# A change to a kernel

A Trainium2 kernel in raw Bass. Each change is traced through the code before it is run; then its result is given, and at the end why.

## The inputs

From the reference program:

~~~python
D_MODEL = 1024
BATCH = 1
SEQ = 1024
DEPTH = 1
D_MIX = D_MODEL
D_POOL = D_MIX // 2
POOL_WINDOWS = (2, 4, 8, 16)
N_POOL_GROUPS = len(POOL_WINDOWS)
POOL_GROUP = D_POOL // N_POOL_GROUPS
HEAD_DIM = 64
D_ATTN = D_MIX - D_POOL
N_HEADS = D_ATTN // HEAD_DIM
N_KV_HEADS = 2
GQA_GROUP = N_HEADS // N_KV_HEADS
D_KV = N_KV_HEADS * HEAD_DIM
WINDOW = 128
BLOCK = 128
IN_WIDTHS = (D_POOL, D_POOL, D_ATTN, D_KV, D_KV, D_ATTN)
D_IN = sum(IN_WIDTHS)
EPS = 1e-6
NEG_INF = -1e30
CHUNK = 64
Q_BLOCK = 128
H_FOX = 8
H_CHK = 8
W_FOX = H_FOX * HEAD_DIM
W_CHK = H_CHK * HEAD_DIM
LEFT_CHUNKS = 8
MAX_REL = 128
N_REL = 2 * MAX_REL + 1
N_BRANCH = 2
D_FF = 4 * D_MODEL
NEG = -1e30
N_IN = 3 * W_FOX + H_FOX + 3 * W_CHK + N_BRANCH * D_MODEL
SPLITS = tuple(np.cumsum([W_FOX, W_FOX, W_FOX, H_FOX, W_CHK, W_CHK, W_CHK]).tolist())
_drawn_inputs = setup_inputs
def setup_inputs(seed=0):
    out = dict(first_inputs(seed))
    for name, value in second_inputs(seed + 1).items():
        if name != "x":
            out[name + "_2"] = value
    return out
def setup_inputs(seed=0):
    import zlib
    import numpy as np
    out = dict(_drawn_inputs(seed))
    spreads = {}
    factors = {'attn_sinks': 5.432,
     'norm1_2': 8.0,
     'rel_bias_2': 3.264,
     'norm2_2': 3.597,
     'final_norm_2': 2.673}
    for name, (base, spread) in spreads.items():
        noise = np.random.default_rng([zlib.crc32(name.encode()), seed]).standard_normal(out[name].shape)
        drawn = base * np.exp(spread * noise) if base else spread * noise
        out[name] = __import__('jax').numpy.asarray(drawn.astype(out[name].dtype))
    for name, factor in factors.items():
        out[name] = (out[name] * factor).astype(out[name].dtype)
    return out
~~~

## The kernel

This version passes the check below. Parts that the changes do not touch are left out, as marked.

~~~python
import concourse.bass as bass
from concourse import mybir
from contextlib import ExitStack
F32 = mybir.dt.float32
F32R = mybir.dt.float32r
ALU = mybir.AluOpType
ACT = mybir.ActivationFunctionType
EPS = 1e-6
NEG = -1e30
BIG = 3.0e38
H = 512
ROUNDS = 4
# ... lines 13 to 22 stand in the diff
    def __init__(self, plan, engine, name, urgency, unit=1, slack=0):
        self.engine, self.name, self.urgency, self.unit = engine, name, urgency, unit
        self.slack = slack
        self.steps = []
        self.sem = plan.scope.enter_context(plan.nc.semaphore(name))
        plan.streams.append(self)
    def __call__(self, cost, emit, *after):
        flat, todo = [], list(after)
        while todo:
            a = todo.pop(0)
            if isinstance(a, (list, tuple)):
                todo = list(a) + todo
            elif a is not None:
                flat.append(a)
        s = Step(self, self.unit * (len(self.steps) + 1), cost, emit, flat)
        self.steps.append(s)
        return s
class Plan:
# ... lines 41 to 43 left out
    def merge(self):
        steps = [s for st in self.streams for s in st.steps]
        for s in steps:
            s.late = s.urgency
        best = None
        for n in range(ROUNDS):
            queues = self.forward(n > 0)
            end = max(s.done for s in steps if s.stream.unit == 1)
            if best is None or end < best[0]:
# ... lines 53 to 55 left out
    def backward(self, queues, end):
        users = {}
        last = {}
        for e, q in queues.items():
            for i, s in enumerate(q):
                users.setdefault(s, [])
                if i + 1 < len(q) and e == "tensor":
                    users[s].append((q[i + 1], 0))
                elif s.value < s.stream.unit * len(s.stream.steps):
                    users[s].append((s.stream.steps[s.value // s.stream.unit], 0))
                for d in s.after:
                    users.setdefault(d, []).append((s, delay(d.stream.engine, e) + s.stream.slack))
        for s in sorted(users, key=lambda s: -s.begin):
            done = min([u.late - gap for u, gap in users[s]], default=end)
            s.late = done - (s.cost + 2500 if s.stream.unit == 16 else s.cost)
    def forward(self, ranked):
        queues = {e: [] for e in ("tensor", "vector", "scalar", "gpsimd", "sync")}
        free = dict.fromkeys(queues, 0.0)
        by = {e: [s for s in self.streams if s.engine == e] for e in queues}
        at = {s.name: 0 for s in self.streams}
        wire = port = 0.0
        left = sum(len(s.steps) for s in self.streams)
        for s in self.streams:
            for st in s.steps:
                st.begin = st.done = None
        while left:
            best = None
            for e, streams in by.items():
                mine = None
                for s in streams:
                    i = at[s.name]
# ... lines 87 to 93 stand in the diff
                        t = max(t, d.done + delay(d.stream.engine, e) + s.slack)
                    if st.shared:
                        t = max(t, port - 130)
                    rank = st.late if ranked else st.urgency
                    if mine is None or (t, rank) < mine[:2]:
                        mine = (t, rank, s.name, st, s)
                if mine and (best is None or mine[0] < best[0]):
                    best = (mine[0], e, mine[3], mine[4])
            if best is None:
                stuck = [(s.name, at[s.name], [(d.stream.name, d.value) for d in s.steps[at[s.name]].after
                                               if d.done is None])
                         for s in self.streams if at[s.name] < len(s.steps)]
                raise ValueError("no step can begin: %r" % stuck[:12])
            t, e, st, s = best
            st.begin = t
            if st.shared:
                port = t + st.cost
            if s.unit == 16:
                wire = max(wire, t + 1600) + st.cost
                st.done = wire + 900
                free[e] = t + 430
            else:
                st.done = t + st.cost
                free[e] = st.done
            at[s.name] += 1
            queues[e].append(st)
            left -= 1
        return queues
    def emit(self, engine, queue):
        seen = {}
        for st in queue:
            for d in st.after:
                if seen.get(d.stream.name, 0) < d.value:
                    engine.wait_ge(d.stream.sem, d.value)
                    seen[d.stream.name] = d.value
            st.emit(engine).then_inc(st.stream.sem, st.stream.unit)
def delay(source, sink):
    return 260 if sink == "tensor" else 200 if source == "tensor" or source == sink else 140
class Ring:
    def __init__(self, n):
        self.n, self.next, self.users = n, 0, [[] for _ in range(n)]
    def take(self):
        i = self.next % self.n
        self.next += 1
        old, self.users[i] = self.users[i], []
        return i, old
    def free(self, i, *steps):
        self.users[i] = [s for s in steps if s is not None]
# ... lines 142 to 145 left out
def act(n):
    return 95 + 0.83 * n
def dve_shared(n):
    return Shared(75 + 1.04 * n)
# ... lines 150 to 155 left out
def two_block_kernel(nc, xt, w1, wo1, w2, wfa, wba, wbb, wo2, wup, wdn, poolw, vec, alibi, relb,
# ... lines 157 to 159 left out
    oad = nc.dram_tensor("oa_scratch", (4, 128, 1024), F32, kind="Internal").ap()
    obd = nc.dram_tensor("ob_scratch", (4, 128, 1024), F32, kind="Internal").ap()
    gd = nc.dram_tensor("gate_scratch", (16, 128, 1024), F32, kind="Internal").ap()
    cd = nc.dram_tensor("c_scratch", (64, 128), F32, kind="Internal").ap()
    x2d = nc.dram_tensor("x2_scratch", (2, 128, 8, H), F32, kind="Internal").ap()
    fd = nc.dram_tensor("f_scratch", (7, 128, 14, H), F32, kind="Internal").ap()
    fsd = nc.dram_tensor("fs_scratch", (2, 128, 4, H), F32, kind="Internal").ap()
    with ExitStack() as scope:
# ... lines 168 to 170 left out
        def region(*groups):
            size = 0
            for g in groups:
                with ExitStack() as st:
                    total = 0
                    for name, shape, dt in g:
# ... lines 177 to 180 left out
                        named[name] = sb(st, name, shape, dt)
                size = max(size, total)
            sb(scope, "hold_%d" % len(holds), [128, size // 4], F32)
            holds.append(size)
# ... lines 185 to 188 left out
        region([("Hh", [128, 2, 8, H], F32R)])
        region([("Hl", [128, 2, 8, H], F32R)])
        Hh, Hl = named["Hh"], named["Hl"]
        Wh = sb(scope, "Wh", [128, 2, 1024], F32R)
        Wl = sb(scope, "Wl", [128, 2, 1024], F32R)
        Wr = sb(scope, "Wr", [128, 3, 1024])
        region([("xa", [128, 2, 8, H], F32)],
# ... lines 196 to 226 left out
        T = named
        xa, C, y, xb, xe = T["xa"], T["C"], T["y"], T["xb"], T["xe"]
        acc, hb = T["acc"], T["hb"]
        def ps(name):
            return scope.enter_context(nc.psum_tensor(name, [128, H], F32))
# ... lines 232 to 251 left out
        a_w = Stream(P, "scalar", "act_weights", 5)
# ... lines 253 to 261 left out
        v_w = Stream(P, "vector", "dve_weights", 5)
# ... lines 263 to 265 left out
        d_w = [Stream(P, "sync", "dma_w%d" % i, 2, 16) for i in range(3)]
        d_x = [Stream(P, "sync", "dma_x%d" % i, 1, 16) for i in range(8)]
# ... lines 268 to 271 left out
        def dma(stream, dst, src, kb, *after):
            return stream(kb * 1024 / 360.0, lambda e: e.dma_start(dst, src), *after)
        def once(name, dst, src, kb, *after, urgency=1):
            return dma(Stream(P, "sync", name, urgency, 16), dst, src, kb, *after)
        raw_ring, w_ring = Ring(3), Ring(2)
        on_pool = [False]
        def split(src, dst_hi, dst_lo, waits, *loads_after, rows=1):
            r, old = raw_ring.take()
            dst = Wr[:, r, :] if rows == 1 else Wr[:, r, :].rearrange("p (n c) -> p n c", n=rows)
            ld = dma(d_w[r], dst, src, 512, old, *loads_after)
            hi = a_w(act(1024), lambda e: e.copy(dst_hi, Wr[:, r, :]), ld, waits)
            sub = g_w if on_pool[0] else v_w
            lo = sub(pool2(1024) if on_pool[0] else dve_shared(1024), lambda e: e.tensor_tensor(
                dst_lo, Wr[:, r, :], dst_hi.bitcast(F32), ALU.subtract), hi, waits)
            raw_ring.free(r, hi, lo)
            return hi, lo
        def weights(src, rows=1):
            w, old = w_ring.take()
            hi, lo = split(src, Wh[:, w, :], Wl[:, w, :], old, rows=rows)
            return w, hi, lo
        def mm_group(out_ap, terms, waits, cost):
            n = len(terms)
            last = None
            for i in range(0, n, 4):
                part = terms[i:i + 4]
                def emit(e, part=part, i=i):
                    for j, (st, mv, _) in enumerate(part):
                        m = e.matmul(out_ap, st, mv, start=(i + j == 0), stop=(i + j == n - 1))
                    return m
                need = [s for t in part for s in t[2]]
                last = pe(cost * len(part), emit, waits if i == 0 else None, need)
            return last
        def product(wslot, hi, lo, kcount, koff, mh, ml, ready, n=H):
            d, old = d_ring.take()
            wh = lambda k: Wh[:, wslot, (koff + k) * 128:(koff + k + 1) * 128]
            wl = lambda k: Wl[:, wslot, (koff + k) * 128:(koff + k + 1) * 128]
            ks = k_order if kcount == 8 else range(kcount)
            terms = [(wh(k), mh(k), ready(k)[0:1] + [hi]) for k in ks]
            terms += [(wh(k), ml(k), ready(k)) for k in ks]
            terms += [(wl(k), mh(k), [lo]) for k in ks]
            return d, mm_group(DB[d][:, 0:n], terms, old, 227 * n // H)
        k_order = list(range(8))
        h_ready = [[None] * 8 for _ in range(2)]
        h_users = [None, None]
        def proj(job, half):
            w, hi, lo = job
            d, t = product(w, hi, lo, 8, 0, lambda k: Hh[:, half, k, :], lambda k: Hl[:, half, k, :],
                           lambda k: h_ready[half][k])
# ... lines 320 to 322 left out
        def flush():
            while later:
                later.pop(0)[1]()
        def run_jobs(order, evac):
            for src, key, halves in order:
                job = weights(src)
                for half in halves:
                    d, t = proj(job, half)
                    w_ring.free(job[0], t)
                    for x in later:
                        x[0] -= 1
                    while later and later[0][0] <= 0:
                        later.pop(0)[1]()
                    f = evac(key, half, d, t)
                    if f:
                        later.append(list(f))
        def split_to(hi_ap, lo_ap, src, n, waits, after, pool_lo):
            hi = a_norm(act(n), lambda e: e.copy(hi_ap, src), after, waits)
            lo = (g_w if pool_lo else v_nlo)(pool2(n) if pool_lo else dve_shared(n), lambda e: e.tensor_tensor(
                lo_ap, src, hi_ap.bitcast(F32), ALU.subtract), hi, after)
            return hi, lo
        c_ld = once("dma_cst", cst[:, :], consts[:, 0:256], 128, urgency=0)
# ... lines 345 to 351 stand in the diff
        vt_free = [warm]
        s_ring.free(0, warm)
        mhalf = g_n(300, lambda e: e.memset(sm[:, 12:16], -0.5))
        ms_t = sb(scope, "ms_t", [128, 8])
        rs_t = sb(scope, "rs_t", [128, 8])
        acc_free = [[], []]
        hb_ring = Ring(3)
        every = slice(0, H)
        def squares(half, k, src, ready, cs=every, add=None):
            part, x, n = acc[:, half, cs], src[:, half, k, cs], cs.stop - cs.start
            if k == 0:
                s = a_sq(act(n), lambda e: e.activation(part, x, ACT.Square), ready, acc_free[half])
            else:
                i, old = hb_ring.take()
                s = a_sq(act(n), lambda e: e.activation(hb[:, i, cs], x, ACT.Square), ready, old)
                s = (add or v_sq)((pool2 if add else dve_shared)(n), lambda e: e.tensor_tensor(
                    part, part, hb[:, i, cs], ALU.add), s, acc_free[half])
                hb_ring.free(i, s)
            acc_free[half] = [s]
        def rstd(half, cs=every, bank=PV, old=None, extra=None):
            old = pv_ring.take()[1] if old is None else old
# ... lines 373 to 379 left out
            a = pe_norm((b1 - b0) * 112 + 350, sums, acc_free[half], old, c_ld)
# ... lines 381 to 391 left out
            return f
        def to_h(half, k, src, gcol, rs, waits):
            i, old = hb_ring.take()
            a = v_norm(dve(H) + 50, lambda e: e.scalar_tensor_tensor(
                hb[:, i, :], src[:, half, k, :], vc[:, gcol + k:gcol + k + 1], PV[:, :], ALU.mult, ALU.mult),
                rs, old, norm_in, loaded)
            hi = a_norm(act(H), lambda e: e.copy(Hh[:, half, k, :], hb[:, i, :]), a, waits)
            lo = v_nlo(dve_shared(H), lambda e: e.tensor_tensor(Hl[:, half, k, :], hb[:, i, :],
                                                          Hh[:, half, k, :].bitcast(F32), ALU.subtract), hi, waits)
            hb_ring.free(i, hi, lo)
            h_ready[half][k] = [hi, lo]
            return a, lo
        norm_in = []
        xl = [[None] * 4 for _ in range(2)]
        d_x[0].urgency = 0
        for i in range(3):
            d_w[i].urgency = 2 * i + 1
# ... lines 409 to 416 stand in the diff
        v_x = [Stream(P, "vector", "dve_x%d" % i, 4 * i) for i in range(2)]
        hb_ring = Ring(2)
        for half in range(2):
# ... lines 420 to 429 stand in the diff
            rs = rstd(half)
            rsb_ready[half] = a_norm(act(H), lambda e, half=half: e.copy(rsb[:, half, :], PV[:, :]), rs)
            pv_ring.free(0, rsb_ready[half])
        norm1_end = [lo] + rsb_ready
        v_sq.urgency = 0
        hb_ring = Ring(4)
        def scaled(half, d, t):
            return v_ev(dve(H), lambda e: e.tensor_tensor(DB[d][:, :], DB[d][:, :], rsb[:, half, :], ALU.mult), t,
                        rsb_ready[half])
        def cols(half):
            return slice(half * H, half * H + H)
        def q_evac(QQ, half, d, t, waits):
            cs, bank = cols(half), DB[d]
            h0 = a_ev(act(H), lambda e: e.activation(QQ(0)[0:64, cs], bank[0:64, :], ACT.Copy, scale=0.125), t, waits)
            h1 = a_ev(act(H), lambda e: e.activation(QQ(1)[64:128, cs], bank[64:128, :], ACT.Copy, scale=0.125), t)
            l0 = v_ev(dve(H), lambda e: e.scalar_tensor_tensor(
                QQ(0)[64:128, cs], bank[0:64, :], 0.125, QQ(0)[0:64, cs].bitcast(F32), ALU.mult, ALU.subtract), h1)
            l1 = v_ev(dve(H), lambda e: e.scalar_tensor_tensor(
                QQ(1)[0:64, cs], bank[64:128, :], 0.125, QQ(1)[64:128, cs].bitcast(F32), ALU.mult, ALU.subtract), h1)
            d_ring.free(d, l1)
            return [h1, l1]
        def k_evac(K, kset, half, d, t, waits):
            cs, bank = cols(half), DB[d]
            r = [slice(0, 64), slice(64, 128)]
            for h in range(2):
                hi = a_ev(act(H), lambda e, h=h: e.copy(K[r[h], h, 0, cs], bank[r[h], :]), t, waits)
            ends = [hi]
            for h in range(2):
                lo = v_ev(dve(H), lambda e, h=h: e.tensor_tensor(
                    K[r[h], h, 1, cs], bank[r[h], :], K[r[h], h, 0, cs].bitcast(F32), ALU.subtract), hi)
                ends.append(lo)
                ends.append(dma(d_k[kset][half][h], K[r[1 - h], h, :, cs].bitcast(F32), K[r[h], h, :, cs].bitcast(F32),
# ... lines 462 to 464 left out
        def v_copy(d, t, scale=None):
            if scale is not None:
                a = v_ev(dve(H), lambda e: e.tensor_tensor(vt[:, :], DB[d][:, :], rsb[:, scale, :], ALU.mult), t,
                         rsb_ready[scale], vt_free[0])
            else:
                a = a_ev(act(H), lambda e: e.copy(vt[:, :], DB[d][:, :]), t, vt_free[0])
            d_ring.free(d, a)
            return a
        def v_evac(V, half, ready, waits):
            d, old = d_ring.take()
# ... lines 475 to 482 left out
            hi = a_ev(act(H), lambda e: e.copy(dst[:, :, :, 0:64], src), t, waits)
            lo = v_ev(dve(H), lambda e: e.tensor_tensor(dst[:, :, :, 64:128], src,
                                                        dst[:, :, :, 0:64].bitcast(F32), ALU.subtract), hi, waits)
# ... lines 486 to 488 left out
        al = once("dma_alibi", alb[:, :, :], alibi, 1024, xl[1][3])
# ... lines 490 to 495 left out
        def swa_front(qt, b):
# ... lines 497 to 499 left out
            si, sold = s_ring.take()
            pi, pold = spr.take()
# ... lines 502 to 504 left out
            def qk(e):
                for hh in range(2):
                    o = S[si][:, hh * 256 + lo_col:hh * 256 + 256]
                    q = QQs[:, qt % 3, hh, b * 128:b * 128 + 128]
                    ks = slice(b * 128 + 128 - n, b * 128 + 128)
                    e.matmul(o, q, Ks[:, g, 0, ks], start=True, stop=False)
                    m = e.matmul(o, q, Ks[:, g, 1, ks], start=False, stop=True)
# ... lines 512 to 521 left out
            for hh in range(2):
                ex = a_exp(act_exp(n), lambda e, hh=hh: e.activation(
                    SPv[:, hh, lo_col:256], SPv[:, hh, lo_col:256], ACT.Exp, bias=nm[:, hh:hh + 1], scale=-1.0,
# ... lines 525 to 528 left out
            nr = [v_nrm(dve2(n), lambda e: e.tensor_scalar(
                      SPv[:, 0, lo_col:256], SPv[:, 0, lo_col:256], ri[:, 0:1], None, ALU.mult), rc),
                  a_nrm(act(n) + 60, lambda e: e.activation(
                      SPv[:, 1, lo_col:256], SPv[:, 1, lo_col:256], ACT.Copy, scale=ri[:, 1:2]), rc)]
            return (qt, b, pi, nr)
        def swa_back(row):
# ... lines 535 to 537 left out
            ti, told = t_ring.take()
            xi, xold = ptr.take()
# ... lines 540 to 550 left out
            hi = a_pt(act(n), lambda e: e.copy(ph[:, lo_col:H], TB[ti][:, lo_col:H]), t, xold, norm1_end)
            lo = v_pt(dve(n), lambda e: e.tensor_tensor(pl[:, lo_col:H], TB[ti][:, lo_col:H],
                                                        ph[:, lo_col:H].bitcast(F32), ALU.subtract), hi, xold)
            t_ring.free(ti, lo)
            _, pvold = pv_ring.take()
            def pv(e):
                todo = [(kb, p) for kb in kbs for p in (ph, pl)]
                for i, (kb, p) in enumerate(todo):
# ... lines 559 to 563 left out
            for hh in range(2):
                ct = C[hh * 64:hh * 64 + 64, half, 4 + qt, (b % 4) * 128:(b % 4) * 128 + 128]
                c = a_o(act(128), lambda e, hh=hh, ct=ct: e.copy(ct, PV[64:128, hh * 128:hh * 128 + 128]), p, norm1_end)
# ... lines 567 to 578 left out
        def silu2(d, t):
            i, old = tg_ring.take()
            a = a_ev(act(H), lambda e: e.activation(tg[:, i, :], DB[d][:, :], ACT.Tanh, scale=0.5), t, old)
# ... lines 582 to 589 left out
        def ev1(key, half, d, t):
            kind, i = key
# ... lines 592 to 603 left out
            elif kind == "ag":
                s, st = silu2(d, t)
                ct = C[:, half, 4 + i, :]
                f = v_ev(dve_shared(H), lambda e: e.scalar_tensor_tensor(ct, ct, 0.5, tg[:, s, :], ALU.mult, ALU.mult),
                         st, o_done[i, half])
                tg_ring.free(s, f)
                c_done[half, 4 + i] = f
            elif kind == "u":
# ... lines 612 to 618 left out
                cp = v_ev(dve(H), lambda e: e.tensor_tensor(into, DB[d][:, :], rsb[:, half, :], ALU.mult), t,
# ... lines 620 to 624 left out
                for lv in range(g + 1):
                    dst, sh = bufs[lv % 2], 1 << lv
                    off2 = off + sh
                    last = v_ev(dve_shared(528 - off2), lambda e, dst=dst, src=src, off2=off2, off=off, sh=sh:
# ... lines 629 to 632 left out
                if half == 0:
                    m = v_ev(90, lambda e: e.tensor_tensor(pt[:, 0:16], src[:, 16:32], rcp[:, g, :], ALU.mult), waits, rc_ld)
                    v_ev(90, lambda e: e.tensor_tensor(pt[:, 0:16], pt[:, 0:16], uu[:, 16:32], ALU.subtract), m)
                    f = v_ev(dve_shared(496), lambda e: e.scalar_tensor_tensor(
                        pt[:, 16:H], src[:, 32:528], 1.0 / w, uu[:, 32:528], ALU.mult, ALU.subtract), last)
                else:
                    f = v_ev(dve_shared(H), lambda e: e.scalar_tensor_tensor(
                        pt, src[:, 16:528], 1.0 / w, uu[:, 16:528], ALU.mult, ALU.subtract), waits)
# ... lines 641 to 645 left out
        def pool_mix(g, half, s, st):
                m, old = d_ring.take()
                mx = pe(858, lambda e: e.matmul(DB[m][:, :], pwt[:, g * 128:g * 128 + 128], pb[:, half, :],
                                                start=True, stop=True), pooled[g, half], old, pw)
                pb_free[half] = mx
                f = v_ev(dve(H), lambda e: e.scalar_tensor_tensor(
                    C[:, half, g, :], DB[m][:, :], sm[:, 8 + g:9 + g], tg[:, s, :], ALU.mult, ALU.mult),
                    mx, st, hsc, norm1_end)
                d_ring.free(m, f)
                tg_ring.free(s, f)
                c_done[half, g] = f
        pooled, gated = {}, {}
        attn1_end = []
        J = lambda lst: [(w1[n], key, halves) for n, key, halves in lst]
        both = [0, 1]
        first = ((12, ("k", 0)), (8, ("q", 0)), (13, ("v", 0)), (9, ("q", 1)))
        places = ((QQs[:, 2, 0, :], QQs[:, 2, 1, :]), (T["W4"][:, 0, :], T["W4"][:, 1, :]),
# ... lines 663 to 687 stand in the diff
        on_pool[0] = True
        d_ring.n = 5
        d_ring.users += [list(s_ring.users[i]) for i in range(2)]
        together(0, resident[0], resident[1])
        together(0, resident[2])
# ... lines 693 to 698 stand in the diff
        w_ring.free(0, together(1, resident[2]))
        w_ring.free(1, together(1, resident[3]))
        flush()
        for i in range(2):
            s_ring.users[i] = d_ring.users[3 + i]
        d_ring.n = 3
        d_ring.next = 0
        attention1(0)
        attention1(1)
        run_jobs(J([(10, ("q", 2), both)]), ev1)
        attention1(2)
        run_jobs(J([(11, ("q", 3), both)]), ev1)
        attention1(3)
        run_jobs(J([(14 + i, ("ag", i), both) for i in range(3)]), ev1)
        attn1_end[:] = st1["end", 3] + st1["end", 2]
        pw = once("dma_poolw", pwt[:, :], poolw, 256, attn1_end)
        rc_ld = once("dma_counts", rcp[:, :, :], consts[:, 256:320], 32, attn1_end)
# ... lines 716 to 723 left out
        for half in range(2):
            for c in range(4):
                xb_ld[half, c] = dma(d_x[half * 4 + c], xb[:, half, 2 * c:2 * c + 2, :],
                                     xt[half, :, 2 * c:2 * c + 2, :], 512, attn1_end, xb_ld.get((half, c - 1)))
        k_order[:] = [4, 5, 6, 0, 1, 2, 3, 7]
        for half in range(2):
            old = h_users[half]
            for i, k in enumerate(k_order):
                h_ready[half][k] = list(split_to(Hh[:, half, k, :], Hl[:, half, k, :], C[:, half, k, :], H,
                                                 old, c_done[half, k], i % 3 == 1))
        y_ready = {}
        def ev2(n, half, d, t):
            cp = a_ev(act(H), lambda e: e.copy(y[:, half, n, :], DB[d][:, :]), t, h_ready[half][n], h_ready[half][7], h_ready[half][k_order[4]])
            d_ring.free(d, cp)
            y_ready[half, n] = cp
            squares(half, n, y, [cp] + attn1_end)
        def residual_and_norm(half):
            rs = rstd(half)
            xs = []
            for k in range(8):
# ... lines 744 to 746 left out
                b = v_res(dve_shared(H), lambda e, yk=yk, xk=xk: e.tensor_tensor(xk, xk, yk, ALU.add), a, xb_ld[half, k // 2])
                xs.append(b)
            pv_ring.free(0, a)
            sp = dma(d_s[half], x1d[half], xb[:, half, :, :], 2048, xs[-1])
            for k in range(8):
                squares(half, k, xb, xs[k])
# ... lines 753 to 756 left out
            return sp, [b, a, lo, h_ready[half][7][0]], xs[-1]
        for half in range(2):
            on_pool[0] = False
            run_jobs([(wo1[n], n, [half]) for n in range(8)], ev2)
            if half == 0:
                x1_spill0, _, y0_end = residual_and_norm(0)
# ... lines 763 to 765 left out
        nb, osb, fat, SP, PTb = T["nb"], T["os"], T["fat"], T["SP"], T["PTb"]
        fT = tg[0:16, :, :].rearrange("p a b -> p (a b)")
        cq, LL, triu = T["cq"], T["LL"], T["triu"]
        tri_ld = once("dma_triu", triu[:, :], consts[:, 320:448], 64, norm2_end)
        f_parts = {}
        def forget_weights():
            r, rold = raw_ring.take()
            w, wold = w_ring.take()
            ld = dma(d_w[r], Wr[:, r, 0:64], wfa, 32, rold)
            src = Wr[:, r, 0:64].rearrange("p (k c) -> p k c", k=8)
            dst = Wh[:, w, 0:128].rearrange("p (k c) -> p k c", k=8)
            hi = a_w(act(64), lambda e: e.copy(dst[:, :, 0:8], src), ld, wold)
            lo = v_w(dve(64), lambda e: e.tensor_tensor(dst[:, :, 8:16], src, dst[:, :, 0:8].bitcast(F32),
                                                        ALU.subtract), hi)
            raw_ring.free(r, hi, lo)
            return w, dst, lo
        def forget_proj(job, half):
            w, Wf, ready = job
            d, old = d_ring.take()
            terms = [(Wf[:, k, :], Hh[:, half, k, :], h_ready[half][k][0:1] + [ready]) for k in range(8)]
            terms += [(Wf[:, k, :], Hl[:, half, k, :], h_ready[half][k]) for k in range(8)]
# ... lines 787 to 789 left out
            c = a_ev(act(H), lambda e: e.copy(fT[:, half * H:half * H + H], DB[d][0:16, :]), t)
            d_ring.free(d, c)
            f_parts[half] = c
        def forget_cumulate():
            _, old = pv_ring.take()
# ... lines 795 to 803 left out
            cp = a_sq(act(128), lambda e: e.copy(ft, PV[:, 0:128].rearrange("p (b c) -> p b c", b=8)), t, norm2_end)
# ... lines 805 to 808 left out
            v = v_res(80, lambda e: e.scalar_tensor_tensor(a_, z, 0.0, m_, ALU.max, ALU.subtract), v)
            a = a_sq(300, lambda e: e.activation(a_, a_, ACT.Exp, scale=-1.0), v)
            v = v_res(80, lambda e: e.tensor_scalar(a_, a_, 1.0, None, ALU.add), a)
            a = a_sq(1600, lambda e: e.activation(a_, a_, ACT.Ln), v)
            v = v_res(80, lambda e: e.tensor_tensor(LL[:, :, :], m_.rearrange("p b h -> p h b"),
                                                   a_.rearrange("p b h -> p h b"), ALU.subtract), a)
# ... lines 815 to 819 left out
            a = a_sq(act(64), lambda e: e.copy(LL[:, :, :], PV[:, 64:128].rearrange("p (h b) -> p h b", h=8)), t)
# ... lines 821 to 826 left out
            a = a_sq(act(128), lambda e: e.activation(triu[0:64, :], PV[0:64, 128:256], ACT.Copy, scale=-1.0), t)
            pv_ring.free(0, a)
            s = dma(d_s[2], cd, triu[0:64, :], 32, a)
            return c1, s
        slot = []
        for par in range(2):
            slot.append({"QQ": T["QQ%d" % par], "K": T["K%d" % par], "V": T["V%d" % par]})
# ... lines 834 to 839 left out
        def head_bias(hd):
            s = hd % 2
            if hd < 8:
                ld = dma(d_nb[s], nb[:, s, :],
                         bass.AP(cd.tensor, hd * 1024, [[0, 128], [1, 1024]]), 512, nb_free[s], cstate["spill"])
                return [ld]
            h = hd - 8
            ld = dma(d_nb[s], nb[:, s, 384:640], relb[h], 128, nb_free[s])
            a = g_b(pool(384), lambda e: e.tensor_copy(nb[:, s, 0:384], vc[:, RELC + h:RELC + h + 1].broadcast_to([128, 384])),
                    nb_free[s], g_b.steps[-1])
            b = g_b(150, lambda e: e.memset(nb[64:128, s, 0:64], NEG), a)
            c = g_b(150, lambda e: e.memset(nb[0:64, s, 576:640], NEG), ld, b)
            return [ld, a, b, c]
        def row_front(hd, qb, bias):
# ... lines 854 to 858 left out
            pi, pold = spr2.take()
# ... lines 860 to 883 left out
            for ci_, (a0, a1) in enumerate(chunks):
                si, sold = s_ring.take()
# ... lines 886 to 900 left out
            ex = a_exp(act_exp(nk), lambda e: e.activation(buf, buf, ACT.Exp, bias=nm, scale=-1.0, accum_out=ls), mx)
# ... lines 902 to 904 left out
        def pair_back(hd, j, rows):
# ... lines 906 to 909 left out
            for kb in range(rows[0]["k0"], q1 + 1):
                qs = [q for q, r in ((0, rows[0]), (1, rows[1])) if r["k0"] <= kb <= 2 * j + q]
                blocks.append((kb, qs))
# ... lines 913 to 915 left out
            for b in full + part:
                if used + len(b[1]) > 4:
                    groups.append(cur)
                    cur, used = [], 0
                cur.append(b)
                used += len(b[1])
            groups.append(cur)
            _, pvold = pv_ring.take()
            n_mm = 2 * len(blocks)
            done = 0
            for gi, grp in enumerate(groups):
                ti, told = t_ring.take()
                xi, xold = ptr2.take()
                lay, off = [], 0
                for kb, qs in grp:
                    lay.append((kb, qs, off))
                    off += 128 * len(qs)
                def tr(e, lay=lay, ti=ti):
                    for kb, qs, o in lay:
                        for i, q in enumerate(qs):
# ... lines 936 to 942 left out
                hi = a_pt(act(off), lambda e, ph=ph, ti=ti, off=off: e.copy(ph, TB[ti][:, 0:off]), t, xold, x_end)
                lo = v_pt(dve(off), lambda e, ph=ph, pl=pl, ti=ti, off=off: e.tensor_tensor(
                    pl, TB[ti][:, 0:off], ph.bitcast(F32), ALU.subtract), hi, xold)
                t_ring.free(ti, lo)
                def pv(e, lay=lay, ph=ph, pl=pl, done=done):
                    i = done
# ... lines 949 to 956 left out
                done += 2 * len(grp)
# ... lines 958 to 960 left out
            oi, oold = os_ring.take()
            c = a_o(act(256), lambda e: e.copy(osb[0:64, oi, :], PV[64:128, 0:256]), pp, oold, x_end)
# ... lines 963 to 966 left out
            w = dma(d_o[oi], dst[h // 2, hh * 64:hh * 64 + 64, j * 256:j * 256 + 256], osb[0:64, oi, :], 64, o)
# ... lines 968 to 976 left out
        def ev3(key, half, d, t):
            kind, pr = key
# ... lines 979 to 1011 left out
        def gates(ids, waits=None):
            def ev(i, half, d, t):
                if waits is None:
                    s, old = tg_ring.take()
# ... lines 1016 to 1018 left out
                a = a_ev(act(H), lambda e: e.activation(dst, DB[d][:, :], ACT.Tanh, scale=0.5), t, old)
                d_ring.free(d, a)
                if waits is None:
                    w = dma(d_g[s], gd[i, :, cols(half)], dst, 256, a)
# ... lines 1023 to 1042 left out
        def load_o(which, src, waits):
            for i in range(4):
                o_ready[which, i] = split(src[i], oh[:, i, :], ol[:, i, :], waits, list(o_spill[which, i].values()))
        def branch(job, n2, half, which):
            w, hi, lo = job
            cs = cols(half)
            return product(w, hi, lo, 4, n2 * 4, lambda k: oh[:, k, cs], lambda k: ol[:, k, cs],
                           lambda k: list(o_ready[which, k]))
# ... lines 1051 to 1055 left out
        def raw_buf(r):
            return Wr[:, r, :] if r < 3 else gap
        def raw_job(src, n):
            r, old = raw4.take()
            return r, dma(d_w4[r], raw_buf(r)[:, 0:n], src, n // 2, old)
        def wslot(buf, i, kn):
            return buf[:, i // 2, (i % 2) * H:(i % 2) * H + kn * 128].rearrange("p (j f) -> p j f", j=kn)
        def operand(src, kn, *ready):
            i, old = wq.take()
            wh, wl = wslot(Wh, i, kn), wslot(Wl, i, kn)
            hi = a_w(act(128 * kn), lambda e: e.copy(wh, src), ready, old)
            lo = v_w(dve_shared(128 * kn), lambda e: e.tensor_tensor(wl, src, wh.bitcast(F32), ALU.subtract), hi, old)
            return i, hi, lo
        def block_of(slot, k):
            return slot[k] if isinstance(slot, list) else slot[:, k, :]
# ... lines 1071 to 1074 left out
        def weight_sums(jobs, cut, kn, which):
            (r0, l0), (r1, l1) = jobs
# ... lines 1077 to 1080 left out
            cost = pool2(128 * kn)
            if 5 in which:
                s1 = g_s(cost, lambda e: e.tensor_tensor(sx[0], A21, A22, ALU.add), l1, sx_users[0])
                s2 = g_s(cost, lambda e: e.tensor_tensor(sx[1], sx[0], A11, ALU.subtract), s1, l0, sx_users[1])
                source[6], source[5] = (sx[1], s2), (sx[0], s1)
                used1.append(s1)
            if 7 in which:
                s3 = g_s(cost, lambda e: e.tensor_tensor(sx[2], A11, A21, ALU.subtract), l0, l1, sx_users[2])
                source.update({1: (A11, l0), 2: (A12, l0), 4: (A22, l1), 7: (sx[2], s3)})
                used0.append(s3)
                used1.append(s3)
            if 5 in which:
                s4 = g_s(cost, lambda e: e.tensor_tensor(sx[3], A12, sx[1], ALU.subtract), s2, l0, sx_users[3])
# ... lines 1094 to 1097 left out
        def group(classes, evac, spare=None):
# ... lines 1099 to 1102 left out
            for jobs, cut, kn, which, act_slots in classes:
                found, used = weight_sums(jobs, cut, kn, which)
# ... lines 1105 to 1109 left out
            for p, bk in early_order if spare else all_order if len(source) == 7 else one_class_order:
# ... lines 1111 to 1118 left out
                first = bk not in begun
                begun.add(bk)
                wh, wl = wslot(Wh, w, kn), wslot(Wl, w, kn)
                terms = [(wh[:, k, :], block_of(sh, k), slot_ready[name][k][0:1] + [hi]) for k in range(kn)]
                terms += [(wh[:, k, :], block_of(sl, k), slot_ready[name][k]) for k in range(kn)]
                terms += [(wl[:, k, :], block_of(sh, k), [lo]) for k in range(kn)]
                t = None
                for i in range(0, len(terms), 4):
                    part = terms[i:i + 4]
                    def emit(e, part=part, i=i, n=len(terms), bank=bank, first=first):
                        for j, (st, mv, _) in enumerate(part):
                            m = e.matmul(bank[:, :], st, mv, start=first and i + j == 0, stop=i + j == n - 1,
                                         skip_group_check=not first)
                        return m
                    t = pe(227 * len(part), emit, (t_ring.users[1] if bk == 3 else gate[bk]) if i == 0 else None,
# ... lines 1134 to 1141 left out
            for i, p in enumerate((5, 6, 7, 3)):
# ... lines 1143 to 1147 left out
        def to_whole_jobs():
            for i in range(2):
                w_ring.users[i] = wq.users[2 * i] + wq.users[2 * i + 1]
            for i in range(3):
                raw_ring.users[i] = raw4.users[i]
            w_ring.next, raw_ring.next = wq.next // 2 % 2, raw4.next % raw4.n % 3
        def to_half_jobs():
            for i in range(4):
                wq.users[i] = list(w_ring.users[i // 2])
            for i in range(3):
                raw4.users[i] = raw_ring.users[i]
            wq.next, raw4.next = w_ring.next % 2 * 2, raw_ring.next % 3
        ma_done = {}
        att_end = pass6 + pass7
        def load_gate(i, *waits):
            ld = dma(d_gl[i % 4], gate_place(i)(i % 8, slice(0, 1024)), gd[i], 512, gate_end[i, 0], gate_end[i, 1],
                     waits, gate_end.get(i - 4))
            gate_end[i] = gate_end[i, 0] = gate_end[i, 1] = ld
# ... lines 1166 to 1171 left out
        place = {"T1": (0, 0), "T3": (1, 0), "T2": (1, 1), "T4": (0, 1)}
# ... lines 1173 to 1175 left out
        for k in range(4):
            ld = dma(d_o4[k], o_raw[:, k, :], oad[k], 512, att_end, list(o_spill[0, k].values()))
            hi = a_t(act(1024), lambda e, k=k: e.copy(oh[:, k, :], o_raw[:, k, :]), ld, pass6)
            lo = v_t(dve_shared(1024), lambda e, k=k: e.tensor_tensor(
                ol[:, k, :], o_raw[:, k, :], oh[:, k, :].bitcast(F32), ALU.subtract), hi, pass6)
            o_split.append([hi, lo])
        for name, k0 in (("B11", 0), ("B21", 2), ("B22", 2)):
            slot_ready[name] = o_split[k0:k0 + 2]
        for name, (half, j) in place.items():
# ... lines 1185 to 1187 left out
        def less(e, out, a, b):
            return e.tensor_tensor(out, a, b, ALU.subtract)
        for k in range(2):
            x = {(t, j): o_raw[:, k + 2 * j, cols(t)] for t in both for j in both}
            made = {}
            made["T1"] = v_t(dve_shared(H), lambda e, x=x: less(e, x[0, 0], x[1, 0], x[0, 0]), o_split[k])
            made["T3"] = v_t(dve_shared(H), lambda e, x=x: less(e, x[1, 0], x[1, 1], x[1, 0]), made["T1"], o_split[k + 2])
            made["T2"] = v_t(dve_shared(H), lambda e, x=x: less(e, x[1, 1], x[1, 1], x[0, 0]), made["T1"], made["T3"])
# ... lines 1196 to 1211 left out
        def branch_evac(n0):
# ... lines 1213 to 1222 left out
            def evac(p, bank, t):
# ... lines 1224 to 1239 left out
                i, dst, key = (2, u3, "u3") if p == 5 else (1, u2, "u2")
# ... lines 1241 to 1296 left out
        for half in both:
# ... lines 1298 to 1301 left out
        for half in range(2):
# ... lines 1303 to 1333 left out
        for half in range(2):
# ... lines 1335 to 1354 left out
        for name, half, k0 in (("B11", 0, 0), ("B21", 0, 4), ("B12", 1, 0), ("B22", 1, 4)):
# ... lines 1356 to 1505 left out
        def reload(half, c, after):
            ld = dma(d_x[half * 4 + c], xe[:, half, 2 * c:2 * c + 2, :], x2d[half, :, 2 * c:2 * c + 2, :], 512,
# ... lines 1508 to 1512 left out
        for st in d_w4:
# ... lines 1514 to 1571 left out
        def next_chunk(which, at):
            c, kn, p0 = chunks[at]
            sent = [s for g in range(p0, p0 + kn) for s in f_spill[g]]
            for i, p in enumerate(classes[which]):
                late = std_done[min(5 + i, 7)] if at == 0 and which == 1 else None
# ... lines 1577 to 1580 left out
        for step in range(18):
# ... lines 1582 to 1592 left out
            parts = []
            for n in sorted(set(at.values()), reverse=True):
                c, kn, _ = chunks[n]
                jobs = [raw_job(wdn[c, 2 * j + i, :, 1024 - 256 * kn:1024], 256 * kn) for i in range(2)]
# ... lines 1597 to 1601 left out
        for half in range(2):
# ... lines 1603 to 1618 left out
        def last_finals(cuts, one, other):
            def scale(k, cs, bank, *after):
# ... lines 1621 to 1637 left out
            done = [g_q(pool2(n), lambda e, xk=xe[:, 1, k, cs]: e.tensor_tensor(xk, xk, spread, ALU.mult), cp, x_add[1, k])
# ... lines 1639 to 1658 left out
        v_fin.urgency = 4
        pv_ring.free(0, final(0))
        v_fin.urgency = 1
# ... lines 1662 to 1664 left out
        places = [(Wh[:, i, :], Wl[:, i, :]) for i in (w_ring.next % 2, 1 - w_ring.next % 2)]
# ... lines 1666 to 1672 left out
        for cs in quarters:
            for n in range(8):
                d, old = d_ring.take()
                hi, lo = last_jobs[n // 2]
                wh, wl = (x[:, n % 2 * H:n % 2 * H + H].rearrange("p (k f) -> p k f", k=4) for x in places[n // 2])
# ... lines 1678 to 1694 left out
        with nc.Block() as block:
            @block.tensor
            def _(e):
                P.emit(e, queues["tensor"])
            @block.vector
            def _(e):
                P.emit(e, queues["vector"])
            @block.scalar
            def _(e):
                P.emit(e, queues["scalar"])
            @block.gpsimd
            def _(e):
                P.emit(e, queues["gpsimd"])
            @block.sync
            def _(e):
                P.emit(e, queues["sync"])
                for s in written:
                    e.wait_ge(s.stream.sem, s.value)
# ... lines 1713 to 1724 left out
def layouts(i):
    import numpy as np
    def jobs(w, k=8):
# ... lines 1728 to 1746 left out
    a = dict(
        xt=i["x"][0].T.reshape(8, 128, 2, H).transpose(2, 1, 0, 3),
        w1=jobs(i["w_in"][0]),
# ... lines 1750 to 1767 left out
~~~

## The check

Each version is built for the chip and then run in the instruction-level simulator with its race detector on. The run must end, and the outputs must be finite and agree with the reference within bounds. A version can fail by a data race, a semaphore race, a deadlock, NaN or inf, wrong values, a read of memory that it has not written, or a refusal by the build. The simulator fills memory that was never written with NaN and refuses most reads of bytes that still belong to an earlier tile. The race detector takes semaphore waits and drains, with what follows from them, as order. Queue order serves between TensorE's matmuls and transposes, except in the row-tile case below; on another engine it does not order a compute instruction's write after an earlier compute instruction's read, whatever the distance. It also counts as data races, when nothing orders them, two engines on one PSUM bank and 32-partition quadrant, reads included; two matmuls from different row tiles of one tiling mode into one bank and quadrant; and two Pool instructions in which different Q7 cores both read or both write the same 16 partitions, the cores being counted from each operand's start partition. A wait on an engine's compute instruction covers its earlier compute instructions. Most reads of SBUF or PSUM bytes last written under another tensor's name are refused, padding included.

## Change 1, to the kernel above

~~~diff
--- before.py
+++ after.py
@@ -13,10 +13,10 @@
 class Shared(float):
     pass
 class Step:
-    __slots__ = ("shared", "stream", "value", "cost", "emit", "after", "begin", "done", "urgency", "late")
+    __slots__ = ("behind", "shared", "stream", "value", "cost", "emit", "after", "begin", "done", "urgency", "late")
     def __init__(self, stream, value, cost, emit, after):
         self.stream, self.value, self.cost, self.emit, self.after = stream, value, cost, emit, after
-        self.begin = self.done = None
+        self.begin = self.done = self.behind = None
         self.shared = isinstance(cost, Shared)
         self.urgency = stream.urgency
 class Stream:
@@ -87,7 +87,7 @@
                     if i >= len(s.steps):
                         continue
                     st = s.steps[i]
-                    if any(d.done is None for d in st.after):
+                    if any(d.done is None for d in st.after) or st.behind and st.behind.begin is None:
                         continue
                     t = free[e]
                     for d in st.after:
@@ -345,7 +345,7 @@
         loaded = once("dma_vec", vc[:, :], vec, 34, urgency=-1)
         nsink = v_norm(dve(8), lambda e: e.tensor_scalar(sm[:, 0:8], vc[:, SINK:SINK + 8], -1.0, None, ALU.mult), loaded)
         hsc = v_norm(dve(4), lambda e: e.tensor_scalar(sm[:, 8:12], vc[:, PSC:PSC + 4], 0.5, None, ALU.mult), loaded)
-        n_warm = 20
+        n_warm = 12
         z = g_n(500, lambda e: e.memset(vt[:, :], 0.0))
         for i in range(n_warm):
             warm = pe_warm(430 if i < 12 else 215, lambda e: e.matmul(S[0][:, 0:128], vt[:, 0:128], vt[:, 0:128], start=True, stop=True), z)
@@ -409,8 +409,11 @@
         for half in range(2):
             for c in range(4):
                 d_x[half * 4 + c].urgency = 4 * half + (2 if c else 0)
-                xl[half][c] = dma(d_x[half * 4 + c], xa[:, half, 2 * c:2 * c + 2, :],
-                                  xt[half, :, 2 * c:2 * c + 2, :], 512)
+                if half + c:
+                    ld = dma(d_x[half * 4 + c], xa[:, half, 2 * c:2 * c + 2, :], xt[half, :, 2 * c:2 * c + 2, :], 512)
+                    xl[half][c] = [ld, ld]
+                else:
+                    xl[0][0] = [once("dma_first%d" % k, xa[:, 0, k, :], xt[0, :, k, :], 256, urgency=k) for k in range(2)]
                 d_x[half * 4 + c].urgency = 1
         rsb, rsb_ready = T["rsb"], [None, None]
         a_x = [Stream(P, "scalar", "act_x%d" % i, 4 * i) for i in range(2)]
@@ -420,10 +423,10 @@
             v_sq.urgency = 4 * half
             for c in range(4):
                 for k in (2 * c, 2 * c + 1):
-                    squares(half, k, xa, xl[half][c])
+                    squares(half, k, xa, xl[half][c][k % 2])
                     g = vc[:, G_PRE + k:G_PRE + k + 1]
                     hi = a_x[half](act(H) + 130, lambda e, k=k, g=g, half=half: e.activation(
-                        Hh[:, half, k, :], xa[:, half, k, :], ACT.Copy, scale=g), xl[half][c], loaded)
+                        Hh[:, half, k, :], xa[:, half, k, :], ACT.Copy, scale=g), xl[half][c][k % 2], loaded)
                     lo = v_x[half](dve_shared(H), lambda e, k=k, g=g, half=half: e.scalar_tensor_tensor(
                         Hl[:, half, k, :], xa[:, half, k, :], g, Hh[:, half, k, :].bitcast(F32), ALU.mult, ALU.subtract), hi)
                     h_ready[half][k] = [hi, lo]
@@ -663,25 +666,41 @@
                   (Wh[:, 0, :], Wl[:, 0, :]), (Wh[:, 1, :], Wl[:, 1, :]))
         def together(half, *jobs):
             banks_ = [d_ring.take() for _ in jobs]
-            for k in range(0, 8, 2):
+            for ks in ((0,), (1,), (2, 3), (4, 5), (6, 7)):
                 for (wh, wl, hi, lo, key), (d, old) in zip(jobs, banks_):
                     for n, (W, X, wr) in enumerate(((wh, Hh, hi), (wh, Hl, hi), (wl, Hh, lo))):
-                        def emit(e, k=k, n=n, W=W, X=X, d=d):
-                            for j in (k, k + 1):
+                        def emit(e, ks=ks, n=n, W=W, X=X, d=d):
+                            for j in ks:
                                 m = e.matmul(DB[d][:, :], W[:, j * 128:j * 128 + 128], X[:, half, j, :],
                                              start=(j + n == 0), stop=(j == 7 and n == 2))
                             return m
-                        t = pe(454, emit, [h_ready[half][j][n == 1] for j in (k, k + 1)], wr, old)
+                        t = pe(227 * len(ks), emit, [h_ready[half][j][n == 1] for j in ks], wr[ks[0] > 1], old)
             h_users[half] = t
             for (wh, wl, hi, lo, key), (d, old) in zip(jobs, banks_):
                 f = ev1(key, half, d, t)
                 if f:
                     later.append(list(f))
             return t
+        def sliced(jobs, parts):
+            took = [raw_ring.take() for _ in jobs]
+            his, los = [[] for _ in jobs], [[] for _ in jobs]
+            for a, b in parts:
+                for i, (src, wh, wl) in enumerate(jobs):
+                    r, old = took[i]
+                    raw = Wr[:, r, a:b]
+                    ld = dma(d_w[r], raw, src[:, a:b], (b - a) / 2, old)
+                    his[i].append(a_w(act(b - a), lambda e, a=a, b=b, raw=raw, wh=wh: e.copy(wh[:, a:b], raw), ld))
+                    los[i].append(v_w(dve_shared(b - a), lambda e, a=a, b=b, raw=raw, wh=wh, wl=wl: e.tensor_tensor(
+                        wl[:, a:b], raw, wh[:, a:b].bitcast(F32), ALU.subtract), his[i][-1]))
+            for i, (r, old) in enumerate(took):
+                raw_ring.free(r, his[i][-1], los[i][-1])
+            return list(zip(his, los))
         a_w.urgency = v_w.urgency = 1
         resident = []
+        opened = sliced([(w1[n], *place) for (n, key), place in zip(first[:2], places)], ((0, 256), (256, 1024)))
         for (n, key), (wh, wl) in zip(first, places):
-            resident.append((wh, wl, *split(w1[n], wh, wl, None), key))
+            hi, lo = opened.pop(0) if opened else ([step, step] for step in split(w1[n], wh, wl, None))
+            resident.append((wh, wl, hi, lo, key))
         a_w.urgency = v_w.urgency = 5
         for i in range(3):
             d_w[i].urgency = 2
@@ -693,6 +712,10 @@
         together(0, resident[3])
         flush()
         together(1, resident[0])
+        opening = [xl[0][0][0], loaded, d_w[0].steps[0], xl[0][0][1], d_w[1].steps[0], xl[0][1][0],
+                   d_w[0].steps[1], d_w[1].steps[1], xl[0][2][0], xl[0][3][0], c_ld, d_w[2].steps[0]]
+        for first_one, second in zip(opening, opening[1:]):
+            second.behind = first_one
         st1["freed"] = together(1, resident[1])
         for i in range(4):
             spr.users[i] = [st1["freed"]]
~~~

### Trace

1. Hunks, in order.
 - `Step` gains a slot `behind`, set to None at init.
 - `forward` skips a stream's head step while `st.behind.begin is None`. This is host-side scheduling only.
 - `n_warm` goes from 20 to 12, which changes the count of warm-up matmuls into `S[0][:, 0:128]`.
 - The first x load (`d_x[0]`, `xa[:, 0, 0:2, :]`) becomes two loads, `dma_first0` and `dma_first1`, each with its own semaphore. `xl[half][c]` becomes a two-element list.
 - `squares` and the `a_x` activation wait on `xl[half][c][k % 2]`.
 - `together` uses k groups (0,), (1,), (2,3), (4,5), (6,7) and waits on `wr[ks[0] > 1]`.
 - New `sliced` loads the first two weight jobs in column parts 0:256 and 256:1024, through `Wr` slots and streams `d_w[r]`. `resident` holds pairs of steps.
 - `opening` chains twelve DMA steps by `behind`.

2. `behind`: could the planner stall? The chain is `dma_first0`, `loaded`, `d_w[0]` step 0, `dma_first1`, `d_w[1]` step 0, `d_x[1]` step 0, `d_w[0]` step 1, `d_w[1]` step 1, `d_x[2]` step 0, `d_x[3]` step 0, `c_ld`, `d_w[2]` step 0. All are on `sync`. Each printed call of these has no `after` step, the fresh ring lists being empty, so each can begin once its predecessor has a `begin`. Within `d_w[0]`, step 0 comes before step 1 in both the chain and the stream. There is no cycle. In Python, `any(...) or st.behind and st.behind.begin is None` groups as intended, and `forward` resets `begin` at its start. What `behind` gives is issue order on the sync queue, since `Plan.emit` writes waits only for `st.after`.

3. Warm-up: 12 matmuls of one zero tile, `vt[:, 0:128]`, written by `memset`. Then `s_ring.free(0, warm)` names the last. Fewer matmuls change no dependency.

4. x loads. For half 0, c 0, `dma_first0` writes `xa[:, 0, 0, :]` and `dma_first1` writes `xa[:, 0, 1, :]`, each [128, 512]. `squares(0, 0)` waits on element 0 and `squares(0, 1)` on element 1. A middle trip, half 0, c 2: `[ld, ld]` covers k = 4 and 5 in one DMA. The last, half 1, c 3: k = 6 and 7 the same. `al = once(..., xl[1][3])` receives a list, which `Stream.__call__` flattens. `d_x[0]` has one step fewer; its later use, `xb_ld`, takes its value from the count of steps actually made. The old row 0:2 is covered by 0 and 1, so no bytes are left unwritten.

5. `together`, first trip: ks = (0,), n = 0 issues j = 0 with `start=(0+0==0)`. n = 1 gives start False; ks = (1,) gives start False. Last trip: ks = (6, 7), n = 2, j = 7 has `stop` true. The bank gets 24 matmuls, as before. Weight columns j*128 for j = 0 and 1 lie in 0:256, whose readiness is `wr[0]`; for j = 2..7 they lie in 256:1024, readiness `wr[1]`. The index `ks[0] > 1` is False for (0,) and (1,), and True from (2, 3) on. For jobs 2 and 3 both entries are the same step. The X operand waits on `h_ready[half][j][n == 1]` per j. These indices all agree.

6. `sliced`, shapes and slots. `raw_ring.take()` twice gives r = 0 and r = 1 with `old` empty. Part (0, 256): `Wr[:, 0, 0:256]` from `w1[12][:, 0:256]`, then the copy to `wh[:, 0:256]` and the subtraction to `wl[:, 0:256]`. Part (256, 1024): the other 768 columns. The column ranges are disjoint, and the `lo` reads `wh` after its own `hi`. Freeing with the last `hi` and `lo` covers the earlier ones on scalar and vector, as a wait on an engine's compute instruction covers its earlier compute instructions. The data ranges themselves do not collide.

7. `sliced`, semaphores. Question: can the wait for part 0 be met by part 1's increments? Both parts call `dma(d_w[r], raw, src[:, a:b], (b - a) / 2, old)`. For r = 0 that is one stream and hence one semaphore, `dma_w0`. Step values are `self.unit * (len(self.steps) + 1)`: 16 for columns 0:256 and 32 for 256:1024. The second load's `after` is `old`, which is empty, so `emit` puts no wait on `dma_w0` before issuing it. The copy of part 0 does `wait_ge(dma_w0, 16)`. Both DMAs add 16 to that semaphore.

8. Could something close this gap? Between the two, the sync queue issues `dma_first1`, `d_w[1]` step 0 and `d_x[1]` step 0. None of these waits on anything in the printed calls, so `dma_w0` step 1 is issued while step 0 may be in flight. The Trainium skill's DMA page states that completion is not FIFO per issuing engine, and that two DMAs in flight sharing a semaphore can let the earlier DMA's wait pass on the later one's increments. So `>= 16` can be met by a mixture, and the copy could read `Wr[:, 0, 0:256]` before it has all landed.

9. Before the change, was `d_w[r]` ever double in flight? `split` passes `old`, holding the previous user's `hi` and `lo`. The `hi` waited for that stream's previous load, so the next load was ordered after it. `sliced` is the printed place that drops this ordering. `d_w[1]` has the same pair, values 16 and 32. After `sliced`, the fourth job takes slot 0 again with `old` = the second part's `hi` and `lo`, which waited for 32, so that third use is ordered.

10. Remaining places. `resident` unpacks five fields with list-valued `hi` and `lo`; `opened.pop(0)` returns one (his, los) pair. Two more semaphores come from `dma_first0` and `dma_first1`; the total cannot be formed from the printed lines. The new slices stay on the engines that already did the same operations.

11. Weighing. Scheduling, accumulation flags, column ranges and x loads agree with each other. The met fault is the pair of unordered increments on `dma_w0` (and likewise `dma_w1`) against the `>= 16` waits of the first weight copies, early in the run and on any schedule the chain permits. The forecast is a semaphore race. The stale read of `Wr` would be its consequence and ranks second.

Verdict before the run: it fails with a semaphore race (chance of passing: 9 in 100).

### Result

The version failed with a semaphore race.

~~~text
SemaphoreRace: Activation (I-16198) waits for semaphore $127 dma_w0 >= 16, which can be met by SP (I-20531) (incremented it to 16) and also by SP (I-20535) (incremented it to 32): on hardware the wait may pass after either.
~~~

## Trying a fix

Steps 7 and 8 found it. `dma_w0` reaches 16 by one SP load and 32 by the other, both from `sliced`; Activation's `>= 16` wait is the copy of columns 0:256. The first parts need their own semaphores, on `dma_w1` too, with the `opening` order kept.

~~~diff
--- before.py
+++ after.py
@@ -689,5 +689,5 @@
                     r, old = took[i]
                     raw = Wr[:, r, a:b]
-                    ld = dma(d_w[r], raw, src[:, a:b], (b - a) / 2, old)
+                    ld = dma(d_w[r] if a else w_open[i], raw, src[:, a:b], (b - a) / 2, old)
                     his[i].append(a_w(act(b - a), lambda e, a=a, b=b, raw=raw, wh=wh: e.copy(wh[:, a:b], raw), ld))
                     los[i].append(v_w(dve_shared(b - a), lambda e, a=a, b=b, raw=raw, wh=wh, wl=wl: e.tensor_tensor(
@@ -697,4 +697,5 @@
             return list(zip(his, los))
         a_w.urgency = v_w.urgency = 1
+        w_open = [d_x[0], Stream(P, "sync", "dma_open", 3, 16)]
         resident = []
         opened = sliced([(w1[n], *place) for (n, key), place in zip(first[:2], places)], ((0, 256), (256, 1024)))
@@ -713,6 +714,6 @@
         flush()
         together(1, resident[0])
-        opening = [xl[0][0][0], loaded, d_w[0].steps[0], xl[0][0][1], d_w[1].steps[0], xl[0][1][0],
-                   d_w[0].steps[1], d_w[1].steps[1], xl[0][2][0], xl[0][3][0], c_ld, d_w[2].steps[0]]
+        opening = [xl[0][0][0], loaded, w_open[0].steps[0], xl[0][0][1], w_open[1].steps[0], xl[0][1][0],
+                   d_w[0].steps[0], d_w[1].steps[0], xl[0][2][0], xl[0][3][0], c_ld, d_w[2].steps[0]]
         for first_one, second in zip(opening, opening[1:]):
             second.behind = first_one
~~~

Each early load then has a semaphore without a second increment in flight. `d_w[0]` next increments behind the second part's `hi` and `lo`; `d_x[0]`, unused since the x split, next increments for `xb`, behind `attn1_end`, which follows the projections that read these weights. One semaphore, `dma_open`, is new, and the total rests on left-out lines. A fault elsewhere that the early stop hid is the larger risk, but slices, flags and slot reuse agree. Chance of passing: 85 in 100.

The patched version passed the check.

The run confirms that with `d_x[0]` and `dma_open` carrying the 0:256 parts, neither race nor another fault is reported; nothing was run on a chip. The patch cures the fault, on `dma_w1` too, keeps the two-part loading and the `opening` order, and gives up one more semaphore. That `attn1_end` follows the projections reading these weights, so that `d_x[0]` may be reused, rests partly on left-out lines. No other printed place needs mending.

## Why change 1 failed

The rule for the chip comes from the Trainium skill's DMA page: each of up to 16 engines posts its own +1, so early completions of a later DMA can fill an earlier DMA's count. A chip could therefore copy weights that have not landed (not run). Before the change, `split` loaded each job whole and passed the slot's previous `hi` and `lo` as `old`, so the wait on the last load came before the next increment.

The trace in hindsight. The forecast was right. Steps 7 and 8 decided it and hold. The three loads that step 8 puts between the two, `dma_first1`, `d_w[1]` step 0 and `d_x[1]` step 0, fit the gap of four between I-20531 and I-20535, which is likely and not proved. Step 9 also holds. That the ring was still fresh at `sliced` rests partly on left-out lines; the counts 16 and 32 in the message settle it for slot 0. The patched version has neither the `dma_w1` pair nor the stale read that step 11 ranks second.

To carry over. When one load is cut into parts that are waited on separately, check that the parts in flight do not share a semaphore; issue order on the sync queue does not make a wait for 16 mean that the first part has landed.
